# A change to a kernel

A Trainium2 kernel in raw Bass. Each change is traced through the code before it is run; then its result is given, and at the end why.

## The inputs

From the reference program:

~~~python
D_MODEL = 1024
BATCH = 1
SEQ = 512
DEPTH = 1
HEAD_DIM = 64
A_HEADS = 4
IDX_HEADS = 8
IDX_DIM = 32
DSA_TOPK_MAX = 256
B_HEADS = 4
B_KV_HEADS = 2
WINDOW = 128
C_HEADS = 4
MOBA_BLOCK = 256
MOBA_TOPK = 3
MOBA_Q_CHUNK = 64
D_HEADS = 4
Q_BLOCK = 128
N_BRANCH = 4
BRANCH_WIDTH = 4 * HEAD_DIM
PEER_HEADS = 8
N_KEYS = 128
N_EXPERTS = N_KEYS * N_KEYS
PEER_QDIM = 128
PEER_TOPK = 16
PEER_CHUNK = 128
LN_EPS = 1e-5
NEG_INF = -1e30
DEEPNORM_ALPHA = (2 * DEPTH) ** 0.25
DEEPNORM_BETA = (8 * DEPTH) ** -0.25
IN_WIDTHS = (
    A_HEADS * HEAD_DIM, HEAD_DIM, HEAD_DIM,
    IDX_HEADS * IDX_DIM, IDX_DIM, IDX_HEADS,
    B_HEADS * HEAD_DIM, B_KV_HEADS * HEAD_DIM, B_KV_HEADS * HEAD_DIM,
    C_HEADS * HEAD_DIM, C_HEADS * HEAD_DIM, C_HEADS * HEAD_DIM,
    D_HEADS * HEAD_DIM, D_HEADS * HEAD_DIM, D_HEADS * HEAD_DIM,
    N_BRANCH * D_MODEL,
)
IN_COLS = sum(IN_WIDTHS)
V_COLUMN_GROUPS = (2, 8, 11, 14)
kernel_name = 'hybrid_dsa_swa_moba_stickbreak_peer'
def setup_inputs(seed: int = 0) -> dict:
    key = jax.random.key(seed)
    ks = jax.random.split(key, 13)
    nrm = lambda k, shape: jax.random.normal(k, shape, jnp.float32)
    x = nrm(ks[0], (BATCH, SEQ, D_MODEL))
    bounds = np.concatenate([[0], np.cumsum(IN_WIDTHS)])
    col_scale = np.ones((IN_COLS,), np.float32)
    for gi in V_COLUMN_GROUPS:
        col_scale[bounds[gi]:bounds[gi + 1]] = DEEPNORM_BETA
    w_in = nrm(ks[1], (DEPTH, D_MODEL, IN_COLS)) * (D_MODEL ** -0.5) * jnp.asarray(col_scale)
    w_branch = nrm(ks[2], (DEPTH, N_BRANCH, BRANCH_WIDTH, D_MODEL)) * (BRANCH_WIDTH ** -0.5 * DEEPNORM_BETA)
    w_out = nrm(ks[3], (DEPTH, D_MODEL, D_MODEL)) * (D_MODEL ** -0.5 * DEEPNORM_BETA)
    attn_sinks = 0.5 * nrm(ks[4], (DEPTH, B_HEADS))
    ln1_g = 1.0 + 0.02 * nrm(ks[5], (DEPTH, D_MODEL))
    ln1_b = 0.02 * nrm(ks[6], (DEPTH, D_MODEL))
    peer_wq = nrm(ks[7], (DEPTH, D_MODEL, PEER_HEADS * PEER_QDIM)) * (D_MODEL ** -0.5)
    peer_subkeys = nrm(ks[8], (DEPTH, PEER_HEADS, 2, N_KEYS, PEER_QDIM // 2)) * ((PEER_QDIM // 2) ** -0.5)
    peer_u = nrm(ks[9], (DEPTH, N_EXPERTS, D_MODEL)) * (D_MODEL ** -0.5 * DEEPNORM_BETA)
    peer_v = nrm(ks[10], (DEPTH, N_EXPERTS, D_MODEL)) * ((PEER_HEADS * PEER_TOPK) ** -0.5 * DEEPNORM_BETA)
    ln2_g = 1.0 + 0.02 * nrm(ks[11], (DEPTH, D_MODEL))
    ln2_b = 0.02 * nrm(ks[12], (DEPTH, D_MODEL))
    return {'x': x, 'w_in': w_in, 'w_branch': w_branch, 'w_out': w_out, 'attn_sinks': attn_sinks,
            'ln1_g': ln1_g, 'ln1_b': ln1_b, 'peer_wq': peer_wq, 'peer_subkeys': peer_subkeys,
            'peer_u': peer_u, 'peer_v': peer_v, 'ln2_g': ln2_g, 'ln2_b': ln2_b}
def setup_inputs(seed=0):
    import zlib
    import numpy as np
    out = dict(_drawn_inputs(seed))
    spreads = {}
    factors = {'attn_sinks': 8.0,
     'ln1_g': 2.697,
     'ln1_b': 2.731,
     'peer_wq': 4.89,
     'peer_subkeys': 4.872,
     'peer_u': 5.183,
     'peer_v': 4.875,
     'ln2_g': 2.827,
     'ln2_b': 2.887}
    for name, (base, spread) in spreads.items():
        noise = np.random.default_rng([zlib.crc32(name.encode()), seed]).standard_normal(out[name].shape)
        drawn = base * np.exp(spread * noise) if base else spread * noise
        out[name] = jnp.asarray(drawn.astype(out[name].dtype))
    for name, factor in factors.items():
        out[name] = (out[name] * factor).astype(out[name].dtype)
    return out
~~~

## The kernel

This version passes the check below. Parts that the changes do not touch are left out, as marked.

~~~python
import concourse.bass as bass
from concourse import mybir
F32 = mybir.dt.float32
F32R = mybir.dt.float32r
U32 = mybir.dt.uint32
ALU = mybir.AluOpType
ACT = mybir.ActivationFunctionType
P = 128
S = 512
NT = S // P
DM = 1024
KC = DM // P
HD = 64
SCALE = HD ** -0.5
# ... lines 15 to 18 left out
EH, EK = 8, 16
NK = 128
ALPHA = 2.0 ** 0.25
# ... lines 22 to 26 left out
N_IDX = 3
N_FIRST = N_IDX + 6
N_FILL = 29
N_ATT = N_FIRST + N_FILL
N_MERGE = 24
U_OUT = N_ATT + N_MERGE
U_WQ = U_OUT + KC
U_EXP = U_WQ + KC
U_VAL = U_EXP + P
U_END = U_VAL + P
RAW = 4
HI_AHEAD = 3
LO_AHEAD = 2
TOK = 32
BANK_EXP = N_ATT + 16
DT = S - P
NB = DT // TOK
# ... lines 44 to 68 stand in the diff
        [("B", h) for h in (0, 2, 1, 3)] + [("A", h) for h in range(NH)]
Y_SLOT = {"A": 0, "B": 2, "C": 4, "D": 6}
SET = {"C": 0, "B": 0, "D": 6, "A": 6}
SLOPE = {"A": SLOPES[0::3], "B": SLOPES[1::3], "C": SLOPES[2::3]}
V_CHUNK = {"A": 0, "C": 1, "D": 3, "B": 5}
# ... lines 74 to 78 left out
V_UNITS = {2: (9, 0), 7: (4, 1), 8: (5, 2), 13: (10, 3), 14: (11, 4), 20: (4, 5)}
QK_DONE = {"C": 7, "D": 13, "B": 20, "A": 27}
MERGE = []
for _c in range(KC):
    if _c >= NH:
        MERGE += [("gate", 4 * _c + _n) for _n in range(4)]
    MERGE.append(("branch", _c))
assert len(MERGE) == N_MERGE
# ... lines 87 to 92 stand in the diff
    return s if s < 8 else s - 8
def keys_of(kind, t):
    return (max(t - 1, 0) * P, (1 if t == 0 else 2) * P) if kind == "B" else (0, (t + 1) * P)
def row_at(kind, t):
    return 2 * P * t if kind == "B" else P * t * (t + 1) // 2
def col_at(kt):
# ... lines 99 to 105 stand in the diff
    raw = at("raw", 0, [P, RAW, DM])
    w_hi = at("w_hi", 16, [P, RAW, DM], F32R)
# ... lines 108 to 110 left out
    R = 80
# ... lines 112 to 117 left out
    ls = [at(f"ls{i}", R + 92 + 4 * i, [P, 2, S]) for i in range(2)]
    bias = ls[0]
    colw = [at(f"colw{i}", R + 100 + 4 * i, [P, 2, S]) for i in range(2)]
    tmp = at("tmp", R + 108, [P, 2, S])
# ... lines 122 to 124 left out
    ident = at("ident", R + 121, [P, P])
# ... lines 126 to 137 left out
    mean_var = small[:, 104:112].rearrange("p (t s) -> p t s", t=4)
    var_eps = small[:, 112:116]
    stdev = small[:, 116:120]
    rstd = small[:, 120:124]
    newton = small[:, 124:128]
    y_hi = [at(f"y_hi{g}", R + kb, [P, S], F32R) for g, kb in enumerate((32, 34, 0, 2, 4, 6, 8, 10))]
    y_lo = [at(f"y_lo{g}", R + kb, [P, S], F32R) for g, kb in enumerate((12, 14, 18, 20, 22, 26, 28, 30))]
    x_tok = at("x_tok", R + 68, [P, NT, DM])
# ... lines 146 to 157 left out
    cand = at("cand", R + 0, [P, EH, EK, EK])
    s_top = at("s_top", R + 8, [P, EH, 2, EK])
    i_top = at("i_top", R + 9, [P, EH, 2, EK], U32)
    c_top = at("c_top", R + 10, [P, EH, EK])
    c_pos = at("c_pos", R + 10.5, [P, EH, EK], U32)
# ... lines 163 to 169 stand in the diff
    left = at("left", R + 16, [P, 4, 4, P])
    right = at("right", R + 24, [P, 4, 4, P])
# ... lines 172 to 175 left out
    h_own = at("h_own", R + 122.5, [P, P])
    w_own = at("w_own", R + 123, [P, P])
    u_got = [at(f"u_got{i}", R + kb, [P, DM]) for i, kb in enumerate((36, 40, 116, 44, 48))]
    v_got = [at(f"v_got{i}", R + 84 + 4 * i, [P, DM]) for i in range(V_SLOTS)]
    own = [at(f"own{i}", R + 108 + 4 * i, [P, DM]) for i in range(2)]
# ... lines 181 to 187 left out
    ps = nc.alloc_psum_tensor("ps", [P, 8, S], F32)
    def sem(name):
        return nc.alloc_semaphore(name)
    const_in, kidx_in, xtok_in, ln_in, sk_in, ln2_in, out_done = (sem(n) for n in (
# ... lines 192 to 194 left out
    hi_done, lo_done, unit_done, bank_read = (sem(n) for n in ("hi_done", "lo_done", "unit_done", "bank_read"))
# ... lines 196 to 198 left out
    item_scores, item_read, t_full, t_read_act, t_read_dve, vt_full, vt_read = (sem(n) for n in (
        "item_scores", "item_read", "t_full", "t_read_act", "t_read_dve", "vt_full", "vt_read"))
    nbias_set, exp_done, sink_exp, probs_set = (sem(n) for n in ("nbias_set", "exp_done", "sink_exp", "probs_set"))
    abs_set, stick_exp, stick_ln, softplus_set, weight_exp = (sem(n) for n in (
        "abs_set", "stick_exp", "stick_ln", "softplus_set", "weight_exp"))
    pv_done, y_set = sem("pv_done"), sem("y_set")
    y_hi_set, y_lo_set, sig_kept, branch_full, merge_step, m_set = (sem(n) for n in (
        "y_hi_set", "y_lo_set", "sig_kept", "branch_full", "merge_step", "m_set"))
    mix_full, norm1_set, scaled1_set = (sem(n) for n in ("mix_full", "norm1_set", "scaled1_set"))
    ffn_full, norm2_set, scaled2_set, last_set = (sem(n) for n in ("ffn_full", "norm2_set", "scaled2_set", "last_set"))
    var_set, std_set, h_set, hT_full, hT_hi, hT_lo = (sem(n) for n in (
        "var_set", "std_set", "h_set", "hT_full", "hT_hi", "hT_lo"))
    sk_zero, sk_hi_set, sk_lo_set, q_hi_set, q_lo_set, sub_full, sub_set = (sem(n) for n in (
        "sk_zero", "sk_hi_set", "sk_lo_set", "q_hi_set", "q_lo_set", "sub_full", "sub_set"))
    lo_pool, lo_dve = sem("lo_pool"), sem("lo_dve")
    gelu_out = [sem(f"gelu_out{i}") for i in range(2)]
    route_step, gexp_in, gexp_done, pick_set, pickT_full, pickT_set = (sem(n) for n in (
        "route_step", "gexp_in", "gexp_done", "pick_set", "pickT_full", "pickT_set"))
# ... lines 217 to 235 stand in the diff
        return ps[:, (2 + n if c >= NH else (7, 6, 4, 5)[n] if c % 2 else (2, 3, 0, 1)[n]), :]
    def index_bank(s):
        return ps[:, 2 + s % 4, :]
    with nc.Block() as block:
        @block.sync
        def _(sp):
# ... lines 242 to 267 left out
            def load_gates(g, part):
# ... lines 269 to 271 left out
                if g == 0:
                    half = GATE_GROUP // 2
                    first = (P - KEPT, 0)[part]
# ... lines 275 to 317 left out
        def _(pool):
            step = [0]
            def link(ins):
                step[0] += 1
                ins.then_inc(const_step, 1)
                pool.wait_ge(const_step, step[0])
# ... lines 324 to 367 left out
            def expert_lo(k):
                n = U_EXP + k + LO_AHEAD
                pool.wait_ge(hi_done, n + 1)
                pool.tensor_tensor(w_lo[:, n % RAW, :], raw[:, n % RAW, :], w_hi[:, n % RAW, :].bitcast(F32),
                                   ALU.subtract).then_inc(lo_pool, 1)
            def get_u(e):
                if e >= U_SLOTS:
                    pool.wait_ge(dot_done, e - U_SLOTS + 1)
                elif e == 3:
                    pool.wait_ge(pick_set, 2)
                pool.indirect_dma_start(
                    out=u_got[e % U_SLOTS][:], out_offset=None, in_=u_rows,
                    in_offset=bass.IndirectOffsetOnAxis(ap=eid[:, e:e + 1], axis=0)).then_inc(u_in[e % U_SLOTS], 16)
            def get_v(e):
                if e >= V_SLOTS:
                    pool.wait_ge(fma_done, e - V_SLOTS + 1)
# ... lines 384 to 404 stand in the diff
                get_v(e)
            pool.wait_ge(ln2_in, 32)
            for t in range(NT - 1):
                times_g(t, ln2_gt, norm2_set, scaled2_set)
                pool.wait_ge(scaled2_set, t + 1)
                pool.tensor_tensor(x_tok[:, t, :], x_tok[:, t, :], ln2_bt[:], ALU.add).then_inc(out_set, 1)
        @block.scalar
        def _(act):
            def split_hi(n):
                act.wait_ge(raw_in[n % RAW], 16 * (n // RAW + 1))
                if n >= RAW:
                    act.wait_ge(unit_done, n - RAW + 1)
# ... lines 417 to 422 left out
            def v_to_tokens(n):
                act.wait_ge(vt_full, V_ORDER.index(n) + 1)
                act.activation(v_tok[:, V_UNITS[n][1]], ps[:, n % 2, :].rearrange("p (t c) -> p t c", t=NT),
                               ACT.Copy).then_inc(vt_read, 1)
# ... lines 427 to 434 left out
            def exponents(s):
                kind, i, n = kind_of(s), s % 4, keys_of(kind_of(s), s % 4)[1]
                if kind != "D":
                    act.wait_ge(nbias_set, soft_item(s) + 1)
                    for ab in range(2):
                        act.activation(row[s % 2][:, ab, :n], row[s % 2][:, ab, :n], ACT.Exp, scale=SCALE,
                                       bias=nbias[:, ab, i:i + 1], accum_out=rsum[:, ab, i:i + 1]).then_inc(exp_done, 1)
                    if kind == "B":
                        for ab in range(2):
                            h = HEADS[2 * (s // 4) + ab][1]
# ... lines 445 to 452 stand in the diff
                n = keys_of(kind_of(s), s % 4)[1]
                if kind_of(s) != "D":
# ... lines 455 to 457 left out
                    act.activation(colw[s % 2][:, :, :n], ps[:, 4:6, :n], ACT.Copy).then_inc(t_read_act, 1)
                else:
                    act.wait_ge(t_read_dve, s - 8 + 1)
                    act.activation(colw[s % 2][:, :, :n], colw[s % 2][:, :, :n], ACT.Exp).then_inc(weight_exp, 1)
# ... lines 462 to 473 left out
            for n in range(N_FIRST):
# ... lines 475 to 479 left out
                if n == N_IDX:
                    v_to_tokens(2)
                if n >= N_IDX:
                    relu_scores(4 * (n - N_IDX))
# ... lines 484 to 499 stand in the diff
                    act.activation(y_hi[pair_slot(p)][:], y[:, pair_slot(p), :], ACT.Copy).then_inc(y_hi_set, 1)
            act.activation(gates[:, 0:4, :], gates[:, 0:4, :], ACT.Sigmoid).then_inc(sig_kept, 1)
            act.wait_ge(pv_done, 2 * N_ITEM)
            act.activation(y_hi[pair_slot(7)][:], ps[:, 7, :], ACT.Copy).then_inc(y_hi_set, 1)
            late = 0
            for k, (kind, c) in enumerate(MERGE):
# ... lines 506 to 508 left out
                if kind == "gate":
                    act.wait_ge(unit_done, n + 1)
# ... lines 511 to 521 left out
            def root(t, var_sem, std_sem):
                act.wait_ge(var_sem, t + 1)
                act.activation(stdev[:, t:t + 1], var_eps[:, t:t + 1], ACT.Sqrt).then_inc(std_sem, 1)
# ... lines 525 to 551 left out
            def gelu_of(j):
                act.wait_ge(unit_done, U_EXP + j + 1)
                kept = j - (P - KEPT)
                if kept >= 0:
                    to = gelu_in[kept // GELU_GROUP][:, kept % GELU_GROUP, :]
                    act.activation(to, ps[:, j % 2, 0:DT], ACT.Gelu).then_inc(bank_read, 1)
                else:
                    if j >= 2:
                        act.wait_ge(gelu_out[j % 2], 16 * (j // 2))
                    act.activation(gelu_t[:, j % 2, :], ps[:, j % 2, 0:DT], ACT.Gelu).then_inc(bank_read, 1)
                    act.wait_ge(bank_read, BANK_EXP + j + 1)
                    act.dma_start(gelu_d[:, j, :], gelu_t[:, j % 2, :]).then_inc(gelu_out[j % 2], 16)
            def expert_unit(j):
                split_hi(U_EXP + j + HI_AHEAD)
                gelu_of(j)
# ... lines 567 to 572 stand in the diff
                ins.then_inc(right_act, 1)
            def take_gates(q):
                body, quad = q // 8, q % 8
                act.wait_ge(gate_full, q + 1)
# ... lines 577 to 583 stand in the diff
                act.wait_ge(gate_read, 8 * body + 8)
                act.dma_start(gate_d[body].rearrange("p j t -> p (j t)"),
                              stage[body % 2][:].rearrange("p j t -> p (j t)")).then_inc(stage_out[body % 2], 16)
            def gate_exp(b):
                act.wait_ge(gexp_in, b + 1)
                act.activation(pick[:, 2, :], pick[:, 2, :], ACT.Exp).then_inc(gexp_done, 1)
# ... lines 590 to 593 left out
            for b in range(1, NT):
# ... lines 595 to 601 left out
                for k in range(MARK_UNITS):
# ... lines 603 to 606 left out
                    split_hi(U_EXP + j + HI_AHEAD)
                    for quad in (q, q + 1):
# ... lines 609 to 614 stand in the diff
                    act.wait_ge(unit_done, U_VAL + j - 3)
                act.activation(gh_hi[:, j % 4, :], gh[:, j % 2, :], ACT.Copy).then_inc(gh_hi_set, 1)
            for j in range(TAIL, P):
                expert_unit(j)
                if j == TAIL:
                    take_gates(N_QUAD - 2)
# ... lines 621 to 636 stand in the diff
            def link(ins):
                step[0] += 1
                ins.then_inc(dve_step, 1)
                dve.wait_ge(dve_step, step[0])
# ... lines 641 to 649 left out
            for s in range(3 * IH):
# ... lines 651 to 657 left out
                else:
                    ins = dve.scalar_tensor_tensor(acc, tmp[:, s % 2, :n], w, acc, ALU.mult, ALU.add)
# ... lines 660 to 672 left out
            def scores(s):
                kind, i, p = kind_of(s), s % 4, s // 4
                n = keys_of(kind, i)[1]
                if kind != "D":
# ... lines 677 to 694 left out
                    if kind == "B":
                        for ab in range(2):
                            h = HEADS[2 * p + ab][1]
                            ins = dve.tensor_scalar(nbias[:, ab, i:i + 1], mx[:, ab, i:i + 1], sink8[:, h:h + 1], -SCALE,
                                                    ALU.max, ALU.mult)
                    else:
                        ins = dve.tensor_scalar(nbias[:, :, i], mx[:, :, i], -SCALE, None, ALU.mult)
                    ins.then_inc(nbias_set, 1)
                else:
# ... lines 704 to 713 stand in the diff
                if kind != "D":
                    dve.wait_ge(exp_done, 2 * (soft_item(s) + 1))
                    if kind == "B":
                        dve.wait_ge(sink_exp, 2 * (s - 16 + 1))
                        link(dve.tensor_tensor(rsum[:, :, i], rsum[:, :, i], esink[:, :, i], ALU.add))
                    link(dve.reciprocal(rinv[:, :, i], rsum[:, :, i]))
                    for ab in range(2):
                        dve.tensor_scalar(row[s % 2][:, ab, :n], row[s % 2][:, ab, :n], rinv[:, ab, i:i + 1],
                                          None, ALU.mult).then_inc(probs_set, 1)
                else:
                    last = slice(i * P, (i + 1) * P)
# ... lines 725 to 769 left out
            for c in range(KC):
                for k, n in enumerate((2, 3, 1, 0)):
# ... lines 772 to 777 left out
                    else:
                        dve.wait_ge(bank_read, N_ATT + 4 * (c - NH) + n + 1)
                    slot = (4 * c + n) % 16
                    dve.tensor_tensor(prod[n][:], branch_bank(c, n), gates[:, slot, :], ALU.mult).then_inc(dve_step, 1)
                    step[0] += 1
                dve.wait_ge(dve_step, step[0])
                dve.tensor_tensor(prod[0][:], prod[0][:], prod[1][:], ALU.add).then_inc(merge_step, 1)
                dve.wait_ge(merge_step, 4 * c + 1)
                dve.tensor_tensor(prod[2][:], prod[2][:], prod[3][:], ALU.add).then_inc(merge_step, 1)
                dve.wait_ge(merge_step, 4 * c + 2)
                dve.tensor_tensor(prod[0][:], prod[0][:], prod[2][:], ALU.add).then_inc(merge_step, 1)
                dve.wait_ge(merge_step, 4 * c + 3)
                dve.tensor_copy(m_hi[:, c, :], prod[0][:]).then_inc(merge_step, 1)
# ... lines 791 to 797 stand in the diff
                link(dve.bn_stats(stats[:, t, 1], x_tok[:, t, S:DM]))
                link(dve.bn_aggr(mean_var[:, t], stats[:, t]))
                dve.tensor_scalar(var_eps[:, one], mean_var[:, t, 1:2], EPS, None, ALU.add).then_inc(var_sem, 1)
# ... lines 801 to 810 stand in the diff
            def plus_b(t, b_tile, scaled, done):
                dve.wait_ge(scaled, t + 1)
                dve.tensor_tensor(x_tok[:, t, :], x_tok[:, t, :], b_tile[:], ALU.add).then_inc(done, 1)
            def last_tile(g_tile, b_tile, done):
                link(dve.tensor_tensor(x_tok[:, NT - 1, :], x_tok[:, NT - 1, :], g_tile[:], ALU.mult))
                dve.tensor_tensor(x_tok[:, NT - 1, :], x_tok[:, NT - 1, :], b_tile[:], ALU.add).then_inc(done, 1)
# ... lines 817 to 821 left out
            def add_sum(t):
                z = x_tok[:, t, :]
                link(dve.scalar_tensor_tensor(
                    z.rearrange("p (a n) -> p a n", a=2), z.rearrange("p (a n) -> p a n", a=2), ALPHA,
                    ps[:, 2 * t:2 * t + 2, :], ALU.mult, ALU.add))
# ... lines 827 to 844 left out
            for h in range(EH):
                dve.wait_ge(q_hi_set, h + 1)
                dve.tensor_tensor(q_lo[:, h, :], ps[:, h, :], q_hi[:, h, :].bitcast(F32), ALU.subtract)\
                    .then_inc(q_lo_set, 1)
            n_step = [0]
            def settled(ins):
# ... lines 851 to 865 stand in the diff
                if e < 2:
                    dve.tensor_scalar(own[e][:], v_got[e % V_SLOTS][:], w_own[:, e:e + 1], None, ALU.mult)\
                        .then_inc(fma_done, 1)
                else:
                    dve.wait_ge(fma_done, e - 1)
                    dve.scalar_tensor_tensor(own[e % 2][:], v_got[e % V_SLOTS][:], w_own[:, e:e + 1], own[e % 2][:],
                                             ALU.mult, ALU.add).then_inc(fma_done, 1)
            def route(b):
# ... lines 874 to 925 left out
                if b == 0:
                    dve.scalar_tensor_tensor(eid[:], pick[:, 0, :], float(NK), pick[:, 1, :], ALU.mult, ALU.add)\
                        .then_inc(eid_set, 1)
# ... lines 929 to 933 left out
                dve.tensor_tensor(to[:].rearrange("p (h k) -> p h k", h=EH), g,
                                  g_sum[:, 1, :].unsqueeze(2).to_broadcast([P, EH, EK]), ALU.mult)\
                    .then_inc(pick_set, 1)
            def spread_picks(b):
# ... lines 938 to 961 stand in the diff
                    dve.wait_ge(gh_lo_set, j - 1)
                if j % GATE_GROUP == 0:
# ... lines 964 to 968 left out
                dve.tensor_tensor(gh[:, j % 2, :].rearrange("p (b t) -> p b t", b=NB),
                                  gate_in[g % 2][:, :, j % GATE_GROUP, :],
                                  gelu_in[m % 2][:, j % GELU_GROUP, :].rearrange("p (b t) -> p b t", b=NB), ALU.mult)\
                    .then_inc(gh_set, 1)
            def gh_low(j):
# ... lines 974 to 979 stand in the diff
                    dot(dots[0])
                    dots[0] += 1
            def fmas_to(n):
                while fmas[0] < min(n, P):
                    if fmas[0] == 0:
                        dve.wait_ge(own_gelu, 1)
# ... lines 986 to 1039 stand in the diff
            def three(out_, l_hi, l_lo, r_hi, r_lo, start, stop):
                pe.matmul(out_, l_hi, r_hi, start=start, stop=False)
                pe.matmul(out_, l_hi, r_lo, start=False, stop=False)
                return pe.matmul(out_, l_lo, r_hi, start=False, stop=stop)
            def project(n, bank):
# ... lines 1045 to 1048 left out
                for c in range(KC):
# ... lines 1050 to 1052 left out
                    last = three(to, w_hi[:, s, cols], w_lo[:, s, cols], tok_hi[:, c, tokens], tok_lo[:, c, tokens],
# ... lines 1054 to 1061 left out
            def v_to_tokens(n):
                pe.wait_ge(bank_read, n + 1)
                for t in range(NT):
                    last = pe.transpose(ps[:, n % 2, t * P:(t + 1) * P], projT[:, V_UNITS[n][0], t * P:(t + 1) * P],
                                        ident[:])
                last.then_inc(vt_full, 1)
# ... lines 1068 to 1076 left out
            def scores(s):
# ... lines 1078 to 1081 left out
                pe.wait_ge(bank_read, QK_DONE[kind])
                if s == 0:
# ... lines 1084 to 1089 stand in the diff
                        rows = slice(HD * ab, HD * ab + HD)
                        q, k = projT[rows, q_slot, :], projT[rows, k_slot, :]
                        if kind == "D":
                            ins = pe.matmul(ps[:, 2 + ab, kt * P:(kt + 1) * P], k[:, kt * P:(kt + 1) * P], q[:, tile_],
# ... lines 1094 to 1096 left out
                        if kind != "D" or kt == i:
                            ins.then_inc(item_scores, 1)
            def wait_t_read(s):
                if kind_of(s) == "D":
                    pe.wait_ge(t_read_dve, s - 8 + 1)
                else:
                    pe.wait_ge(t_read_act, soft_item(s) + 1)
            def weights(s):
# ... lines 1105 to 1107 left out
                if kind == "D":
                    pe.wait_ge(softplus_set, s - 8 + 1)
                    for ab in range(2):
                        for kt in range(i + 1):
                            for k2 in range(kt, i + 1):
                                last = pe.matmul(ps[:, 4 + ab, kt * P:(kt + 1) * P],
                                                 (neg_after if k2 == kt else neg_ones)[:],
                                                 row[s % 2][:, ab, k2 * P:(k2 + 1) * P], start=k2 == kt, stop=k2 == i)
                else:
                    pe.wait_ge(probs_set, 2 * (soft_item(s) + 1))
                    for ab in range(2):
                        for j in range(keys_of(kind, i)[1] // P):
                            block_ = slice(j * P, (j + 1) * P)
                            last = pe.transpose(ps[:, 4 + ab, block_], row[s % 2][:, ab, block_], ident[:])
# ... lines 1122 to 1140 left out
            def branch(c, b):
                n = N_ATT + MERGE.index(("branch", c))
                pe.wait_ge(lo_done, n + 1)
                pe.wait_ge(y_lo_set, {2: 2, 3: 4, 1: 6, 0: 8}[b])
                if c == 0 and b in (2, 3):
                    pe.wait_ge(bank_read, N_ATT)
                elif c == 0:
# ... lines 1148 to 1153 stand in the diff
                    pe.wait_ge(merge_step, 4 * c - (7 if c < NH else 3))
                for c2 in range(2):
                    g = 2 * b + c2
                    cols = slice(g * P, (g + 1) * P)
                    last = three(branch_bank(c, b), w_hi[:, n % RAW, cols], w_lo[:, n % RAW, cols],
                                 y_hi[g][:], y_lo[g][:], c2 == 0, c2 == 1)
                last.then_inc(unit_done if b == 0 else branch_full, 1)
            for n in range(N_FIRST):
                att_unit(n)
                if n == N_IDX:
                    pe.wait_ge(consts, 1)
                    v_to_tokens(2)
                if n >= N_IDX:
                    index_scores(4 * (n - N_IDX))
# ... lines 1168 to 1189 stand in the diff
                n = N_ATT + k
                if kind == "gate":
                    pe.wait_ge(bank_read, max(N_ATT + late - 1, N_ATT))
                    if late < 2:
                        pe.wait_ge(merge_step, 4 * 2 + 1)
# ... lines 1195 to 1201 stand in the diff
                tile_ = slice(column * P, (column + 1) * P)
                h = [(ps[:, 2 * t + a, :], w_hi[:, s, a * S:a * S + S], w_lo[:, s, a * S:a * S + S]) for a in range(2)]
# ... lines 1204 to 1206 left out
                for o, wh, wl in h:
                    last = pe.matmul(o, l_lo[:, tile_], wh, start=False, stop=stop)
                return last
            def last_units(first, tiles, ready, operands, full, between, before=0):
                for t in tiles:
                    for k in range(RAW):
# ... lines 1213 to 1216 left out
                        last = add_tile(n, t, *operands(k), False, k == RAW - 1, t - before)
# ... lines 1218 to 1222 left out
            def transpose_h(t):
                pe.wait_ge(h_set, t + 1)
                for c in range(KC):
                    last = pe.transpose(ps[:, 2 * t + c // 4, (c % 4) * P:(c % 4 + 1) * P],
                                        x_tok[:, t, c * P:(c + 1) * P], ident[:])
                last.then_inc(hT_full, 1)
            def project_half(n, bank, half):
# ... lines 1230 to 1232 left out
                for c in range(KC):
                    cols = slice(c * P, (c + 1) * P)
                    last = three(ps[:, bank, tokens], w_hi[:, n % RAW, cols], w_lo[:, n % RAW, cols],
# ... lines 1236 to 1239 left out
            for c in range(RAW):
                pe.wait_ge(lo_done, U_OUT + c + 1)
                pe.wait_ge(m_set, c + 1)
                for t in ((0, 3, 1, 2) if c == 0 else range(NT)):
                    if c == 0 and t == 1:
                        pe.wait_ge(merge_step, 4 * (KC - 1) + 1)
                    last = add_tile(U_OUT + c, t, m_hi[:, c, :], m_lo[:, c, :], c == 0, False, t)
# ... lines 1247 to 1265 left out
            for f in range(16):
# ... lines 1267 to 1269 left out
                for a in range(2):
                    h = 2 * (f % 4) + a
                    tile_ = slice(t * P, (t + 1) * P)
                    last = three(ps[:, 2 + f % 4, 2 * NK * a:2 * NK * a + 2 * NK], q_hi[:, h, tile_], q_lo[:, h, tile_],
                                 sk_hi[:, h, :], sk_lo[:, h, :], True, True)
                last.then_inc(sub_full, 1)
            def expert_unit(j):
                if j >= 2:
                    pe.wait_ge(bank_read, BANK_EXP + j - 1)
                project(U_EXP + j, j % 2)
# ... lines 1280 to 1295 stand in the diff
                expert_unit(j)
            pe.wait_ge(sub_set, 16)
            for b in range(1, NT):
                for k in range(ROUTE_UNITS):
# ... lines 1300 to 1307 left out
            def value_unit(j):
# ... lines 1309 to 1311 left out
                for t in range(1, NT):
                    last = add_tile(n, t, gh_hi[:, j % 4, :], gh_lo[:, j % 4, :], j == 0, False, t - 1)
# ... lines 1314 to 1321 left out
def kernel(x, w_in, w_branch, w_out, attn_sinks, ln1_g, ln1_b, peer_wq, peer_subkeys,
# ... lines 1323 to 1336 left out
    gate = [w["g"][:, (g % 4) * DM + (g // 4) * P:(g % 4) * DM + (g // 4) * P + P] for g in range(32)]
# ... lines 1338 to 1376 left out
~~~

## The check

Each version is built for the chip and then run in the instruction-level simulator with its race detector on. The run must end, and the outputs must be finite and agree with the reference within bounds. A version can fail by a data race, a semaphore race, a deadlock, NaN or inf, wrong values, a read of memory that it has not written, or a refusal by the build. The simulator fills memory that was never written with NaN and refuses most reads of bytes that still belong to an earlier tile.

## Change 1, to the kernel above

~~~diff
--- before.py
+++ after.py
@@ -44,25 +44,22 @@
 N_QUAD = DT // 4
 FIRST_UNITS, ROUTE_UNITS, MARK_UNITS = 16, 14, 16
 TAIL = FIRST_UNITS + 3 * (ROUTE_UNITS + MARK_UNITS)
-MARK_DOTS = 16
-TAIL_DOTS = 92
+MARK_DOTS = 28
 U_SLOTS, V_SLOTS = 5, 6
-V_GELU = 20
+FMA_START, FMA_END = 2, P - 12
 KEPT = 8
 GATE_GROUP, GELU_GROUP = 16, 4
 def routed_at(j):
     return FIRST_UNITS + (j - 1) * (ROUTE_UNITS + MARK_UNITS)
-def lo_plan():
-    plan, pool, dve = {}, 0, 0
-    for n in range(U_EXP + LO_AHEAD, U_END):
-        k = n - LO_AHEAD - U_EXP
-        if k < FIRST_UNITS or (k < TAIL and (k - FIRST_UNITS) % (ROUTE_UNITS + MARK_UNITS) < ROUTE_UNITS):
-            pool += 1
-            plan[n] = ("pool", pool)
-        else:
-            dve += 1
-            plan[n] = ("dve", dve)
-    return plan
+def dots_by(k):
+    if k < 0:
+        return 0
+    b, at = divmod(k - FIRST_UNITS, ROUTE_UNITS + MARK_UNITS)
+    if k < FIRST_UNITS:
+        return 0
+    if k >= TAIL:
+        return min(P, 3 * MARK_DOTS + (P - 3 * MARK_DOTS) * (k - TAIL + 1) // (P - TAIL - 3))
+    return MARK_DOTS * b + max(0, MARK_DOTS * (at - ROUTE_UNITS + 1) // MARK_UNITS)
 def right_by(q):
     return ("dve", q // 4 + 1) if q % 4 == 3 else ("act", q + 1 - (q + 1) // 4)
 HEADS = [("C", h) for h in range(NH)] + [("D", h) for h in range(NH)] + \
@@ -87,6 +84,9 @@
 Y_SPLIT = {25: (0, 1), 26: (2,), 27: (3,), 28: (4,), 29: (5,), 30: (6,)}
 N_ITEM = 32
 V_ORDER = sorted(V_UNITS)
+def unit_at(s):
+    n = N_FIRST + s - (s > 16) - (s > 20)
+    return None if s in (16, 20) or n >= N_ATT or s < 0 else n
 def kind_of(s):
     return HEADS[2 * (s // 4)][0]
 def soft_item(s):
@@ -99,7 +99,6 @@
     return S * kt - P * kt * (kt - 1) // 2
 def peer_block(nc, xT, x_rows, w_units, u_units, v_rows, u_rows, sinks, ln1_g, ln1_b, subk, ln2_g, ln2_b,
                gelu_d, gate_d, out):
-    lo_by = lo_plan()
     base = 16512
     def at(name, kb, shape, dt=F32):
         return nc.alloc_sbuf_tensor_at(name, shape, dt, offset=base + int(kb * 1024))
@@ -163,7 +162,6 @@
     c_row = at("c_row", R + 11, [P, EH * EK], U32)
     c_col = at("c_col", R + 11.5, [P, EH * EK], U32)
     pick = at("pick", R + 12, [P, 3, P])
-    i_T = at("i_T", R + 13.5, [P, 2, P])
     g_T = at("g_T", R + 14.5, [P, P])
     g_sum = at("g_sum", R + 15.5, [P, 2, EH])
     match = at("match", R + 0, [P, 4, 4, P])
@@ -217,19 +215,23 @@
     match_set, right_act, right_dve, gate_full, gate_read = (sem(n) for n in (
         "match_set", "right_act", "right_dve", "gate_full", "gate_read"))
     stage_out = [sem(f"stage_out{i}") for i in range(2)]
-    eid_set, dot_done, own_gelu, fma_done = (sem(n) for n in ("eid_set", "dot_done", "own_gelu", "fma_done"))
+    eid_set, dot_done, own_gelu, fma_done, own_x = (sem(n) for n in (
+        "eid_set", "dot_done", "own_gelu", "fma_done", "own_x"))
     u_in = [sem(f"u_in{i}") for i in range(U_SLOTS)]
     v_in = [sem(f"v_in{i}") for i in range(V_SLOTS)]
     gate_back = [sem(f"gate_back{i}") for i in range(2)]
     gelu_back = [sem(f"gelu_back{i}") for i in range(2)]
-    gh_set, gh_hi_set, gh_lo_set, var2_set, std2_set, out_set = (sem(n) for n in (
-        "gh_set", "gh_hi_set", "gh_lo_set", "var2_set", "std2_set", "out_set"))
+    gh_set, gh_hi_set, gh_lo_set, var2_set, std2_set, out_set, shift_set = (sem(n) for n in (
+        "gh_set", "gh_hi_set", "gh_lo_set", "var2_set", "std2_set", "out_set", "shift_set"))
     def wait_lo(engine, n):
         if n < U_EXP + LO_AHEAD:
             engine.wait_ge(lo_done, n + 1)
         else:
-            by, count = lo_by[n]
-            engine.wait_ge(lo_pool if by == "pool" else lo_dve, count)
+            first = U_EXP + LO_AHEAD
+            if n < first + P:
+                engine.wait_ge(lo_pool, n - first + 1)
+            else:
+                engine.wait_ge(lo_dve, n - first - P + 1)
     def pair_slot(p):
         return Y_SLOT[HEADS[2 * p][0]] + p % 2
     def branch_bank(c, n):
@@ -384,21 +386,20 @@
                 pool.indirect_dma_start(
                     out=v_got[e % V_SLOTS][:], out_offset=None, in_=v_rows.rearrange("p a d -> (p a) d"),
                     in_offset=bass.IndirectOffsetOnAxis(ap=eid[:, e:e + 1], axis=0)).then_inc(v_in[e % V_SLOTS], 16)
+            got = [0]
+            def rows_to(n):
+                while got[0] < min(n, P):
+                    get_u(got[0])
+                    got[0] += 1
             for k in range(FIRST_UNITS):
                 expert_lo(k)
             pool.wait_ge(eid_set, 1)
-            for e in range(3):
-                get_u(e)
-            for b in range(1, NT):
-                for k in range(ROUTE_UNITS):
-                    expert_lo(routed_at(b) + k)
-                if b == 1:
-                    for e in range(3, U_SLOTS):
-                        get_u(e)
-                for i in range(MARK_DOTS):
-                    get_u(U_SLOTS + MARK_DOTS * (b - 1) + i)
-            for e in range(U_SLOTS + 3 * MARK_DOTS, P):
-                get_u(e)
+            rows_to(3)
+            for k in range(FIRST_UNITS, P):
+                expert_lo(k)
+                if k >= FIRST_UNITS + ROUTE_UNITS:
+                    rows_to(dots_by(k - 1) + U_SLOTS)
+            rows_to(P)
             for s in range(2):
                 pool.wait_ge(stage_out[s], 16 * (NB // 2))
             for e in range(P):
@@ -445,8 +446,12 @@
                             act.activation(esink[:, ab, i:i + 1], sink_t[:, h:h + 1], ACT.Exp,
                                            bias=nbias[:, ab, i:i + 1]).then_inc(sink_exp, 1)
                 else:
+                    if s - 8 >= 2:
+                        act.wait_ge(t_read_dve, s - 8 - 1)
+                    act.wait_ge(item_scores, 2 * (s + 1))
+                    act.activation(ls[s % 2][:, :, :n], ps[:, 2:4, :n], ACT.Abs).then_inc(abs_set, 1)
                     act.wait_ge(abs_set, s - 8 + 1)
-                    act.activation(ls[s % 2][:, :, :n], ls[s % 2][:, :, :n], ACT.Exp).then_inc(stick_exp, 1)
+                    act.activation(ls[s % 2][:, :, :n], ls[s % 2][:, :, :n], ACT.Exp, scale=-SCALE).then_inc(stick_exp, 1)
                     act.wait_ge(stick_exp, s - 8 + 1)
                     act.activation(ls[s % 2][:, :, :n], ls[s % 2][:, :, :n], ACT.Ln, bias=1.0).then_inc(stick_ln, 1)
             def weights(s):
@@ -484,16 +489,16 @@
             v_to_tokens(7)
             v_to_tokens(8)
             for s in range(-1, N_ITEM):
-                n = N_FIRST + s
+                n = unit_at(s)
                 if s + 1 < N_ITEM:
                     exponents(s + 1)
                 if s >= 0:
                     weights(s)
-                    if n < N_ATT:
+                    if n is not None:
                         unit(n)
-                    if n - 1 in V_UNITS and n - 1 >= N_FIRST:
-                        v_to_tokens(n - 1)
-                    if s == 30:
+                        if n - 1 in V_UNITS and n - 1 >= N_FIRST:
+                            v_to_tokens(n - 1)
+                    if s == 31:
                         split_hi(N_ATT + HI_AHEAD)
                 for p in Y_SPLIT.get(s, ()):
                     act.wait_ge(y_set, p + 1)
@@ -567,6 +572,7 @@
             def scale_match(q):
                 s, quad = q % 4, q % 32
                 act.wait_ge(match_set, q + 1)
+                act.wait_ge(pickT_set, q // 32 + 1)
                 for t in range(4):
                     tok = slice(4 * quad + t, 4 * quad + t + 1)
                     ins = act.activation(right[:, s, t, :], match[:, s, t, :], ACT.Copy, scale=g_T[:, tok])
@@ -577,7 +583,7 @@
                 if quad == 0 and body >= 2:
                     act.wait_ge(stage_out[body % 2], 16 * (body // 2))
                 act.activation(stage[body % 2][:, :, 4 * quad:4 * quad + 4],
-                               ps[:, 2 + q % 4, :].rearrange("p (t j) -> p j t", t=4), ACT.Copy).then_inc(gate_read, 1)
+                               ps[:, 2 + q % 3, :].rearrange("p (t j) -> p j t", t=4), ACT.Copy).then_inc(gate_read, 1)
                 if quad == 7:
                     store_gates(body)
             def store_gates(body):
@@ -609,6 +615,11 @@
                         if right_by(quad)[0] == "act":
                             scale_match(quad)
                     gelu_of(j)
+            def finish_norm(t):
+                root(t, var2_set, std2_set)
+                act.wait_ge(shift_set, t + 1)
+                act.activation(x_tok[:, t, :], x_tok[:, t, :], ACT.Identity, scale=rstd[:, t:t + 1],
+                               bias=newton[:, t:t + 1]).then_inc(norm2_set, 1)
             def gh_high(j):
                 act.wait_ge(gh_set, j + 1)
                 if j >= 4:
@@ -621,16 +632,17 @@
                     take_gates(N_QUAD - 1)
                 if j >= P - 3:
                     gh_high(j - (P - 3))
+            act.wait_ge(dot_done, P)
+            act.activation(h_own[:], h_own[:], ACT.Gelu).then_inc(own_gelu, 1)
             for j in range(P):
                 if U_VAL + j + HI_AHEAD < U_END:
                     split_hi(U_VAL + j + HI_AHEAD)
                 if j + 3 < P:
                     gh_high(j + 3)
-                if j == V_GELU:
-                    act.wait_ge(dot_done, P)
-                    act.activation(h_own[:], h_own[:], ACT.Gelu).then_inc(own_gelu, 1)
-            for t in range(NT):
-                root(t, var2_set, std2_set)
+                if j == FMA_END + 1:
+                    finish_norm(0)
+            for t in range(1, NT):
+                finish_norm(t)
         @block.vector
         def _(dve):
             step = [0]
@@ -704,10 +716,6 @@
                     dve.wait_ge(item_scores, 2 * (s + 1))
                     dve.tensor_scalar(tmp[:, :, :n], ps[:, 2:4, :n], SCALE, None, ALU.mult).then_inc(item_read, 1)
                     dve.wait_ge(item_read, s + 1)
-                    if s - 8 >= 2:
-                        dve.wait_ge(t_read_dve, s - 8 - 1)
-                    dve.scalar_tensor_tensor(ls[s % 2][:, :, :n], tmp[:, :, :n], -1.0, tmp[:, :, :n],
-                                             ALU.mult, ALU.min).then_inc(abs_set, 1)
             def scores_end(s):
                 kind, i = kind_of(s), s % 4
                 n = keys_of(kind, i)[1]
@@ -791,7 +799,7 @@
                 dve.wait_ge(merge_step, 4 * c + 4)
                 dve.tensor_tensor(m_lo[:, c, :], prod[0][:], m_hi[:, c, :].bitcast(F32), ALU.subtract).then_inc(m_set, 1)
                 dve.wait_ge(m_set, c + 1)
-            def norm(t, add, var_sem, std_sem, done, meanwhile=lambda: None):
+            def norm(t, add, var_sem, std_sem, done, meanwhile=lambda: None, on_act=False):
                 z, one = x_tok[:, t, :], slice(t, t + 1)
                 add(t)
                 dve.bn_stats(stats[:, t, 0], x_tok[:, t, 0:S])
@@ -801,10 +809,13 @@
                 meanwhile()
                 dve.wait_ge(std_sem, t + 1)
                 link(dve.reciprocal(rstd[:, one], stdev[:, one]))
-                link(dve.scalar_tensor_tensor(newton[:, one], rstd[:, one], var_eps[:, one], rstd[:, one],
-                                              ALU.mult, ALU.mult))
+                link(dve.tensor_scalar(newton[:, one], var_eps[:, one], rstd[:, one], rstd[:, one], ALU.mult, ALU.mult))
                 link(dve.tensor_scalar(newton[:, one], newton[:, one], -0.5, 1.5, ALU.mult, ALU.add))
-                link(dve.tensor_tensor(rstd[:, one], rstd[:, one], newton[:, one], ALU.mult))
+                link(dve.tensor_scalar(rstd[:, one], rstd[:, one], newton[:, one], None, ALU.mult))
+                if on_act:
+                    dve.tensor_scalar(newton[:, one], mean_var[:, t, 0:1], rstd[:, one], -1.0, ALU.mult, ALU.mult)\
+                        .then_inc(shift_set, 1)
+                    return
                 dve.tensor_scalar(z, z, mean_var[:, t, 0:1], rstd[:, one], ALU.subtract, ALU.mult).then_inc(done, 1)
                 if t == NT - 1:
                     dve.wait_ge(done, t + 1)
@@ -851,15 +862,15 @@
                 n_step[0] += 1
                 ins.then_inc(route_step, 1)
                 dve.wait_ge(route_step, n_step[0])
-            def expert_lo(k):
-                n = U_EXP + k + LO_AHEAD
+            def value_lo(k):
+                n = U_VAL + k + LO_AHEAD
                 dve.wait_ge(hi_done, n + 1)
                 dve.tensor_tensor(w_lo[:, n % RAW, :], raw[:, n % RAW, :], w_hi[:, n % RAW, :].bitcast(F32),
                                   ALU.subtract).then_inc(lo_dve, 1)
             def dot(e):
                 dve.wait_ge(u_in[e % U_SLOTS], 16 * (e // U_SLOTS + 1))
                 dve.tensor_tensor_reduce(
-                    out=u_got[e % U_SLOTS][:], in0=u_got[e % U_SLOTS][:], in1=x_tok[:, 0, :], scale=1.0, scalar=0.0,
+                    out=u_got[e % U_SLOTS][:], in0=u_got[e % U_SLOTS][:], in1=ps[:, 6:8, :].rearrange("p a n -> p (a n)"), scale=1.0, scalar=0.0,
                     op0=ALU.mult, op1=ALU.add, accum_out=h_own[:, e:e + 1]).then_inc(dot_done, 1)
             def fma(e):
                 dve.wait_ge(v_in[e % V_SLOTS], 16 * (e // V_SLOTS + 1))
@@ -938,24 +949,19 @@
                 dve.wait_ge(pickT_full, b)
                 if b > 1:
                     dve.wait_ge(gate_full, 32 * (b - 1))
-                settled(dve.tensor_copy(i_T[:], ps[:, 6, 0:2 * P].rearrange("p (a t) -> p a t", a=2)))
-                dve.tensor_copy(g_T[:], ps[:, 6, 2 * P:3 * P]).then_inc(pickT_set, 1)
-                dve.wait_ge(pickT_set, b)
+                dve.tensor_copy(g_T[:], ps[:, 5, 2 * P:3 * P]).then_inc(pickT_set, 1)
             def mark(q):
                 s, quad = q % 4, q % 32
                 if q >= 4:
                     dve.wait_ge(gate_full, q - 3)
-                tok = slice(4 * quad, 4 * quad + 4)
+                first, second, gate = (ps[:, 5, a * P + 4 * quad:a * P + 4 * quad + 4].unsqueeze(2).to_broadcast([P, 4, P])
+                                       for a in range(3))
                 numbers = iota[:].unsqueeze(1).to_broadcast([P, 4, P])
-                dve.tensor_tensor(left[:, s, :, :], numbers, i_T[:, 0, tok].unsqueeze(2).to_broadcast([P, 4, P]),
-                                  ALU.is_equal)
-                dve.tensor_tensor(match[:, s, :, :], numbers, i_T[:, 1, tok].unsqueeze(2).to_broadcast([P, 4, P]),
-                                  ALU.is_equal).then_inc(match_set, 1)
+                dve.tensor_tensor(left[:, s, :, :], numbers, first, ALU.is_equal)
+                dve.tensor_tensor(match[:, s, :, :], numbers, second, ALU.is_equal).then_inc(match_set, 1)
                 if right_by(q)[0] == "dve":
                     dve.wait_ge(match_set, q + 1)
-                    dve.tensor_tensor(right[:, s, :, :], match[:, s, :, :],
-                                      g_T[:, tok].unsqueeze(2).to_broadcast([P, 4, P]), ALU.mult)\
-                        .then_inc(right_dve, 1)
+                    dve.tensor_tensor(right[:, s, :, :], match[:, s, :, :], gate, ALU.mult).then_inc(right_dve, 1)
             def times_gelu(j):
                 g, m = j // GATE_GROUP, j // GELU_GROUP
                 if j >= 2:
@@ -974,6 +980,21 @@
                 dve.wait_ge(gh_hi_set, j + 1)
                 dve.tensor_tensor(gh_lo[:, j % 4, :], gh[:, j % 2, :], gh_hi[:, j % 4, :].bitcast(F32),
                                   ALU.subtract).then_inc(gh_lo_set, 1)
+            def add_ffn(t):
+                if t == 0:
+                    z = x_tok[:, 0, :]
+                    dve.wait_ge(fma_done, P)
+                    link(dve.scalar_tensor_tensor(z, z, ALPHA, own[0][:], ALU.mult, ALU.add))
+                    link(dve.tensor_tensor(z, z, own[1][:], ALU.add))
+                elif t < NT - 1:
+                    dve.wait_ge(ffn_full, t)
+                    add_sum(t)
+                else:
+                    dve.wait_ge(unit_done, U_END)
+                    add_sum(t)
+            ffn = (add_ffn, var2_set, std2_set, norm2_set)
+            def settle_tile(t):
+                norm(t, *ffn, on_act=True)
             dots, fmas = [0], [0]
             def dots_to(n):
                 while dots[0] < min(n, P):
@@ -986,54 +1007,41 @@
                         settled(dve.tensor_tensor(w_own[:], g_own[:], h_own[:], ALU.mult))
                     fma(fmas[0])
                     fmas[0] += 1
+            dve.tensor_copy(ps[:, 6:8, :].rearrange("p a n -> p (a n)"), x_tok[:, 0, :]).then_inc(own_x, 1)
             route(0)
+            dve.wait_ge(own_x, 1)
             for b in range(1, NT):
                 route(b)
-                expert_lo(routed_at(b) + ROUTE_UNITS)
                 spread_picks(b)
                 for k in range(MARK_UNITS):
-                    if k > 0:
-                        expert_lo(routed_at(b) + ROUTE_UNITS + k)
                     for quad in (2 * k, 2 * k + 1):
                         mark(32 * (b - 1) + quad)
-                    dots_to(MARK_DOTS * (b - 1) + k + 1)
+                    dots_to(dots_by(routed_at(b) + ROUTE_UNITS + k))
             for j in range(TAIL, P):
-                expert_lo(j)
                 if j >= P - 3:
                     if j == P - 3:
                         for i in range(2):
                             dve.wait_ge(gelu_out[i], 16 * (P - KEPT) // 2)
                     times_gelu(j - (P - 3))
-                dots_to(3 * MARK_DOTS + (TAIL_DOTS - 3 * MARK_DOTS) * (j - TAIL + 1) // (P - TAIL))
+                dots_to(dots_by(j))
                 if j >= P - 2:
                     gh_low(j - (P - 2))
             for j in range(P):
                 if j + LO_AHEAD < P:
-                    expert_lo(P + j)
+                    value_lo(j)
                 if j + 3 < P:
                     times_gelu(j + 3)
-                dots_to(TAIL_DOTS + (P - TAIL_DOTS) * (j + 1) // (V_GELU + 1))
-                if j > V_GELU + 2:
-                    fmas_to(P * (j - V_GELU - 2) // (P - V_GELU - 3))
+                if j >= FMA_START:
+                    fmas_to(P * (j - FMA_START + 1) // (FMA_END - FMA_START))
                 if j + 2 < P:
                     gh_low(j + 2)
+                if j == FMA_END + 1:
+                    dve.wait_ge(ln2_in, 32)
+                    settle_tile(0)
             fmas_to(P)
-            def add_ffn(t):
-                if t == 0:
-                    z = x_tok[:, 0, :]
-                    dve.wait_ge(fma_done, P)
-                    link(dve.scalar_tensor_tensor(z, z, ALPHA, own[0][:], ALU.mult, ALU.add))
-                    link(dve.tensor_tensor(z, z, own[1][:], ALU.add))
-                elif t < NT - 1:
-                    dve.wait_ge(ffn_full, t)
-                    add_sum(t)
-                else:
-                    dve.wait_ge(unit_done, U_END)
-                    add_sum(t)
-            ffn = (add_ffn, var2_set, std2_set, norm2_set)
-            dve.wait_ge(ln2_in, 32)
-            for t in range(NT):
-                norm(t, *ffn)
+            for t in range(1, NT):
+                settle_tile(t)
+            dve.wait_ge(norm2_set, NT)
             last_tile(ln2_gt, ln2_bt, last_set)
         @block.tensor
         def _(pe):
@@ -1084,6 +1092,8 @@
                     pe.wait_ge(relu_done, 3 * IH)
                 else:
                     pe.wait_ge(item_read, s)
+                    if kind_of(s - 1) == "D":
+                        pe.wait_ge(abs_set, s - 8)
                 k0, n = keys_of(kind, i)
                 for kt in range(i + 1 if kind == "D" else 1):
                     for ab in range(2):
@@ -1148,6 +1158,8 @@
                     pe.wait_ge(item_read, N_ITEM)
                 elif c == 1 and b in (2, 3):
                     wait_t_read(N_ITEM - 1)
+                elif c == 1 and b == 1:
+                    pe.wait_ge(y_set, 7)
                 elif c == 1:
                     pe.wait_ge(y_lo_set, 8)
                 else:
@@ -1168,22 +1180,22 @@
             v_to_tokens(7)
             v_to_tokens(8)
             for s in range(-1, N_ITEM):
-                n = N_FIRST + s
+                n = unit_at(s)
                 if s + 1 < N_ITEM:
                     scores(s + 1)
                 if s >= 0:
                     weights(s)
                     if s >= 1:
                         outputs(s - 1)
-                    if n < N_ATT:
+                    if n is not None:
                         att_unit(n)
-                    if n - 1 in V_UNITS and n - 1 >= N_FIRST:
-                        v_to_tokens(n - 1)
-                for b in {29: (2, 3), 31: (1,)}.get(s, ()):
-                    branch(0, b)
+                        if n - 1 in V_UNITS and n - 1 >= N_FIRST:
+                            v_to_tokens(n - 1)
+            for b in (2, 3, 1):
+                branch(0, b)
             outputs(N_ITEM - 1)
-            branch(1, 2)
-            branch(1, 3)
+            for b in (2, 3, 1):
+                branch(1, b)
             branch(0, 0)
             late = 0
             for k, (kind, c) in enumerate(MERGE):
@@ -1195,7 +1207,7 @@
                     project(n, late % 2)
                     late += 1
                     continue
-                for b in {0: (), 1: (1, 0)}.get(c, (2, 3, 1, 0)):
+                for b in {0: (), 1: (0,)}.get(c, (2, 3, 1, 0)):
                     branch(c, b)
             def add_tile(n, t, l_hi, l_lo, start, stop, column):
                 s = n % RAW
@@ -1280,16 +1292,16 @@
             def turn_picks(b):
                 pe.wait_ge(pick_set, b + 1)
                 for k in range(3):
-                    last = pe.transpose(ps[:, 6, k * P:(k + 1) * P], pick[:, k, :], ident[:])
+                    last = pe.transpose(ps[:, 5, k * P:(k + 1) * P], pick[:, k, :], ident[:])
                 last.then_inc(pickT_full, 1)
             def gates_of(q):
                 s = q % 4
                 by, count = right_by(q)
                 pe.wait_ge(right_act if by == "act" else right_dve, count)
-                if q >= 4:
-                    pe.wait_ge(gate_read, q - 3)
+                if q >= 3:
+                    pe.wait_ge(gate_read, q - 2)
                 for t in range(4):
-                    last = pe.matmul(ps[:, 2 + q % 4, t * P:(t + 1) * P], left[:, s, t, :], right[:, s, t, :],
+                    last = pe.matmul(ps[:, 2 + q % 3, t * P:(t + 1) * P], left[:, s, t, :], right[:, s, t, :],
                                      start=True, stop=True)
                 last.then_inc(gate_full, 1)
             for j in range(1, FIRST_UNITS):
~~~

### Trace

1. Hunks in order.
- Constants: `MARK_DOTS` 28, `FMA_START, FMA_END = 2, 116`; `lo_plan` replaced by `dots_by`.
- `unit_at`: attention units skip s=16 and s=20.
- `i_T` removed; semaphores `own_x`, `shift_set` added; `wait_lo` recounted.
- Pool: all 128 expert lows, with row gathers interleaved.
- ACT: D items take Abs from PSUM banks 2-3; the unit schedule changes; `scale_match` waits `pickT_set`; gate banks become `2 + q % 3`; `finish_norm` is added; the own Gelu moves.
- DVE: abs removed, norm uses tensor_scalar and `on_act`, dots read banks 6:8, marks read bank 5, tile 0 settles at j=117.
- PE: `abs_set` wait, branch order, picks in bank 5, three gate banks.

2. Low counts. `first = U_EXP+2`. Pool k=0..127 covers n=first..first+127, and `n - first + 1` gives 1..128. `value_lo(0)` writes n=U_VAL+2=first+128, awaited as `lo_dve` 1; j=125 is the last and gives 126, for n=U_END-1. The counts match.

3. Can Pool rows and DVE dots block each other? After `expert_lo(k)`, Pool gathers up to `dots_by(k-1)+5`, so its last row waits `dot_done >= dots_by(k-1)`.
- k=30: at=13 for k-1 gives 0, so rows 3 and 4 wait only `pick_set` 2. Lows through unit 32 already exist.
- k=46: `dots_by(45)` = 28·16/16 = 28, which DVE reaches after marks k=45.
- Tail: P-TAIL-3 = 19; j=124 gives 84+44 = 128. The step per unit is at most 3, below the 5 slots.
DVE therefore always finds its rows issued, and neither side blocks.

4. Dots from banks 6:8. `dve.tensor_copy(ps[:, 6:8, :]...)` follows the `q_lo` loop, which waited `q_hi_set` 8, so ACT and DVE have both read banks 6 and 7. It writes fp32, and `dve.wait_ge(own_x, 1)` precedes every dot. A dot has one PSUM tensor input, which is legal for VectorE. Does another writer reach banks 6-7? Sub-scores use 2-5, experts 0-1, gates 2-4, picks 5. Value units for t=3 write banks 6-7, and they consume `gh_lo` of j=0. DVE makes that at j=126 by `gh_low(j - (P - 2))`, after the last dot at j=124. The value unit's own wait is left out.

5. Picks in bank 5. PE waits `sub_set` 16 before routing. For b>1, `pick_set` b+1 comes from `route(b)`, after DVE's marks of b-1 in its strict FIFO. Marks read bank 5 after `pickT_full` b. ACT reads `g_T` after the new `pickT_set` wait, and its overwrite waits `gate_full` 32(b-1). Each mark has only one PSUM input.

6. Gate banks. q=3 reuses bank 2 and waits `gate_read` 1; the last, q=95, waits 93, so item 92 was taken. ACT's tail takes N_QUAD-2 and N_QUAD-1, so it lags by two, inside the three banks. The lines with the inner takes are left out.

7. D items. ACT waits `item_scores` 2(s+1), i.e. 18 at s=8, then reads `ps[:, 2:4, :n]`. DVE waits the same value and reads the same banks into `tmp`. PE overwrites only after `item_read` s and `abs_set` s-8 (s=9: 1; s=16: 8). `ls` reuse waits `t_read_dve` s-9, that is item s-2; at s=10 this is 1. Exp of -SCALE·|x| equals the old value. The data are ordered against every visible write.

8. Do those two reads conflict? The Trainium skill's PSUM page says ScalarE and VectorE reads of one bank and quadrant at once do collide on silicon. Nothing printed orders these two. No byte is written by either, so a detector based on data hazards has nothing to report; one that models collisions by bank would report it. This remains the real exposure.

9. `bias = ls[0]` shares the bytes ACT now writes at s=8. Visible order runs `item_read` 8, PE, `item_scores` 18, ACT. Uses of `bias` are left out, so only a read later than item 7's `item_read` would matter.

10. Unit schedule. s=15→24, s=17→25, s=19→27, s=21→28, s=30→37; s=31→38 is None. All 29 fillers run. A scores at s=24 need `bank_read` 27, and units through 29 have been issued. B at s=16 needs 20, with 23 issued. `split_hi(41)` at s=31 needs `unit_done` 38, given by unit 37 at s=30.

11. Branches. `branch(1,1)` targets bank 6 and waits `y_set` 7, while pair 7 occupies bank 7. `branch(0,1)` in bank 3 waits `item_read` 32. `branch_full` order is 2,3,1 then 2,3,1, matching the DVE loop. `unit_done` still goes c=0 before c=1.

12. Early fmas. At j=2 DVE waits `own_gelu`; ACT issues it after tail `gh_high(2)` and `dot_done` 128, both reachable. Gathers into `v_got` now begin late in the tail, after the `stage_out` waits. Could `gelu_t` lie there? The DVE wait on `gelu_out`, ahead of the first `gh_lo` write, suggests it shares bytes with `gh_lo`, which always lived beside `v_got`; the addresses are left out.

13. Early norm. fmas reach 128 at j=115 (128·114/114). At j=117 `fma_done` 128 holds. DVE gives `var2_set` 1; ACT at its own j=117 has passed `gh_high(120)`, matching DVE's `times_gelu(120)`. ACT root, DVE `shift_set`, ACT Identity: z·rstd - mean·rstd, the same value. The last tile waits `norm2_set` 4.

14. The moved `dve.wait_ge(ln2_in, 32)` at j=117 precedes `value_lo(118)`. If the ln2 load were issued only after every weight load, the wait could hang, since late raw slots need later lows. The issuing lines are left out, so no cycle is shown.

15. Weighing. Counts, slots, banks and arithmetic close. The riskiest new access is ACT's Abs read of banks 2-3 beside DVE's read; its overwrite is closed by `pe.wait_ge(abs_set, s - 8)`, while the read pair itself stays unordered. The second risk is the ln2 wait. Neither is shown to fail by printed lines, so the forecast is a pass with moderate confidence.

Verdict before the run: it passes the check (chance of passing: 66 in 100).

### Result

The version failed with a data race.

~~~text
PsumBankConflict: PSUM bank conflict (core 0): Activation READ(ps) and the earlier DVE READ(ps) both use PSUM bank 2, partitions 0-31, and nothing orders them: the earlier instruction is DVE instruction #139 and engine Activation is only synchronized with DVE instructions through #129.
Prior Instruction I-5998 : DVE TensorScalarPtr wait:S[item_scores]>=18 out=[dt.float32@tmp_65_set:[[1024, 128], [512, 2], [1, 128]]] in=[dt.float32@ps_set+1024:[[4096, 128], [512, 2], [1, 128]], 0.125] op0=AluOpType.mult reverse0=False op1=AluOpType.bypass reverse1=False apply_transpose=False is_tensor_scalar_addr=False is_scalar_tensor_tensor=False is_tensor_tensor_scan=False negate_second_output=False  update:S[item_read]++1
Current Instruction I-2748 : ACT Activation wait:S[item_scores]>=18 out=[dt.float32@ls0_61_set:[[1024, 128], [512, 2], [1, 128]]] in=[dt.float32@ps_set+1024:[[4096, 128], [512, 2], [1, 128]], 0, 1, 0] func=ActivationFunctionType.Abs  update:S[abs_set]++1
~~~

## Trying a fix

Step 8 found it: at `item_scores` 18 the ACT Abs and DVE's `tensor_scalar` (#139) both read bank 2, and ACT is synchronized only through #129. ACT must wait for DVE's `item_read` of the same item; that increment already exists and implies the scores.

~~~diff
--- before.py
+++ after.py
@@ -449,5 +449,5 @@
                     if s - 8 >= 2:
                         act.wait_ge(t_read_dve, s - 8 - 1)
-                    act.wait_ge(item_scores, 2 * (s + 1))
+                    act.wait_ge(item_read, s + 1)
                     act.activation(ls[s % 2][:, :, :n], ps[:, 2:4, :n], ACT.Abs).then_inc(abs_set, 1)
                     act.wait_ge(abs_set, s - 8 + 1)
~~~

At s=8 `item_read` 9 comes from DVE #139 after `item_scores` 18, so both the PE writes and the DVE read precede Abs. The PE wait on `abs_set` keeps the next item's scores and DVE read behind it. DVE's read needs nothing from this Abs, so no cycle appears. The remaining risks are faults hidden so far: the early `ln2_in` wait and left-out address overlaps in the expert phase. Chance of passing: 73 in 100.

The patched version failed with a data race.

~~~text
RaceCondition: Single-core race (core 0)
WRITE(ps) without proper synchronization with prior op READ(ps) which is DVE instruction #558, but this WRITE is only synchronized with DVE instructions through #551.
Prior Instruction I-6809 : DVE TensorTensor wait:S[q_hi_set]>=7 out=[dt.float32r@q_lo_106_set+3072:[[4096, 128], [1, 512]]] in=[dt.float32@ps_set+3072:[[4096, 128], [1, 512]], dt.float32@q_hi_105_set+3072:[[4096, 128], [1, 512]]] op=AluOpType.subtract  update:S[q_lo_set]++1
Current Instruction I-6812 : DVE TensorCopy out=[dt.float32@ps_set+3072:[[4096, 128], [1, 1024]]] in=[dt.float32@x_tok_93_set:[[4096, 128], [1, 1024]]]  update:S[own_x]++1
~~~

### A second try, on top of the first

The first try's cause was right: the Abs conflict is gone, and a fault it hid now shows. The current instruction is the change's `dve.tensor_copy(ps[:, 6:8, :]...)` with `own_x`; the prior one, DVE #558, is the `q_lo` subtraction of h=6, which waits `q_hi_set` 7 and reads from element 3072, that is bank 6. The loop waits only for ACT's `q_hi_set`, so DVE is synchronized with itself only through #551, before h=0. Step 4 counted ACT's reads but took DVE's program order as enough. The copy also overwrites bank 7, read at h=7. Each subtraction raises `q_lo_set`, so the repair is a wait for all `EH` of them before the copy. The other printed DVE reuses have a link or a semaphore between them.

~~~diff
--- before.py
+++ after.py
@@ -1008,4 +1008,5 @@
                     fma(fmas[0])
                     fmas[0] += 1
+            dve.wait_ge(q_lo_set, EH)
             dve.tensor_copy(ps[:, 6:8, :].rearrange("p a n -> p (a n)"), x_tok[:, 0, :]).then_inc(own_x, 1)
             route(0)
~~~

Eight subtractions give `q_lo_set` 8, and all precede the wait in DVE's program, so it cannot block. It covers the reads of banks 6 and 7, while `q_hi_set` 8 covers ACT's. Dots already wait `own_x` 1. Remaining risks lie later: the early `ln2_in` wait at j=117, and address overlaps of `own` or `v_got` with left-out tiles now that the fmas begin at j=2. The printed orderings otherwise close. Chance of passing: 72 in 100.

The patched version passed the check.

The run confirms both waits together, in the simulator and not on a chip. They cure both faults. The data-moving instructions stay the same; what is given up is the overlap of ACT's Abs read with DVE's scaling read, which could not be kept. PE's `abs_set` wait is still needed, because `item_read` does not imply that Abs is done. The run ended, so the forecast's worry over `ln2_in` did not come true. The first hunk alone did not pass; the second was not run alone. No run here shows whether the second fault would change a value on a chip.

## Why change 1 failed

The Trainium skill's PSUM page and the first message give the rule: two engines on one bank and quadrant must be ordered, reads included. Before the change DVE alone read these scores, and took the absolute value from `tmp`.

The second rule is the second message's: a DVE write over bytes that DVE itself has read must be ordered after those reads by a wait or an explicit drain, since the check does not take queue order for it. Before the change dots read `x_tok`, and no such copy into banks 6 and 7 existed.

On a chip the fault is harmful: that page reports status 1004 and wrong data for colliding ScalarE and VectorE reads whenever the two overlap. This kernel was not run on one.

The trace in hindsight. Step 8 found the exact pair, quoted the chip rule and left open whether the detector goes by data hazards or by bank. The message shows that it goes by bank. Step 15 repeated that the read pair "stays unordered" and still forecast a pass; its "Neither is shown to fail by printed lines" is false for this pair, which the printed waits leave unordered against the quoted rule. Its "Counts, slots, banks and arithmetic close" is false as to the banks, both for this pair and for the copy into banks 6 and 7.

Step 4 also claims too much. It infers that "ACT and DVE have both read banks 6 and 7", but the waits on `q_hi_set` show that for ACT only; DVE's own `q_lo` reads are merely issued earlier on its queue. The second run reports this as a race, which the first fault had hidden.

The `ln2_in` worry of step 14 was left open. The patched version keeps that wait at the same place and ends, so it does not hang there.

To carry over. When a change gives another engine an access to a PSUM bank, check that any two engines' accesses to the same bank and quadrant, two reads included, are ordered with each other, not only against the writer. A shared wait on the producer's semaphore releases both readers at once. When it adds a write over bytes that the same engine has read, look for a wait on those reads' completion or an explicit drain, not for program order.
